# A change to a kernel

A Trainium2 kernel in Tile. Each change is traced through the code before it is run; then its result is given, and at the end why.

## The inputs

From the reference program:

~~~python
D_MODEL = 1024
BATCH = 1
SEQ = 1024
DEPTH = 2
MEM_LEN = 256
EPS = 1e-6
GLA_HEADS = 4
GLA_DV = 96
GLA_DK = 48
GLA_QK = GLA_HEADS * GLA_DK
GLA_WIDTH = GLA_HEADS * GLA_DV
GLA_GATE_RANK = 16
GLA_TAU = 16.0
GLA_CHUNK = 64
CONV_WIDTH = 256
CONV_K = 3
MLA_HEADS = 6
MLA_NOPE = 64
MLA_ROPE = 32
MLA_V = 64
MLA_Q_RANK = 256
MLA_KV_RANK = 256
MLA_WIDTH = MLA_HEADS * MLA_V
ROPE_BASE = 10000.0
Q_BLOCK = 128
D_MIX = GLA_WIDTH + CONV_WIDTH + MLA_WIDTH
MEM_HEADS = 4
MEM_HEAD_DIM = 128
MEM_INNER = MEM_HEADS * MEM_HEAD_DIM
IN_SPLITS = (GLA_QK, GLA_QK, GLA_WIDTH, GLA_GATE_RANK, GLA_WIDTH,
             CONV_WIDTH, CONV_WIDTH, CONV_WIDTH, CONV_WIDTH,
             MLA_Q_RANK, MLA_KV_RANK, MLA_ROPE, MLA_WIDTH)
IN_WIDTH = sum(IN_SPLITS)
kernel_name = 'hybrid_gla_shortconv_mla_memory_trunk'
_drawn_inputs = setup_inputs
def setup_inputs(seed: int = 0) -> dict:
    key = jax.random.key(seed)
    ks = jax.random.split(key, 24)
    f32 = jnp.float32
    def dense(k, fan_in, fan_out):
        return jax.random.normal(k, (DEPTH, fan_in, fan_out), f32) * (fan_in ** -0.5)
    def gain(k, n):
        return 1.0 + 0.02 * jax.random.normal(k, (DEPTH, n), f32)
    x = jax.random.normal(ks[0], (BATCH, SEQ, D_MODEL), f32)
    mem = jax.random.normal(ks[1], (BATCH, MEM_LEN, D_MODEL), f32)
    offset = jax.random.randint(ks[2], (BATCH, 1), 0, 1024, dtype=jnp.int32)
    positions = jnp.arange(SEQ, dtype=jnp.int32)[None, :] + offset
    return {
        'x': x,
        'mem': mem,
        'positions': positions,
        'norm_mix': gain(ks[3], D_MODEL),
        'w_in': dense(ks[4], D_MODEL, IN_WIDTH),
        'gla_w_gate': dense(ks[5], GLA_GATE_RANK, GLA_QK),
        'gla_b_gate': 0.02 * jax.random.normal(ks[6], (DEPTH, GLA_QK), f32),
        'gla_norm': gain(ks[7], GLA_DV),
        'conv_w': jax.random.normal(ks[8], (DEPTH, CONV_K, CONV_WIDTH), f32) * (CONV_K ** -0.5),
        'mla_q_norm': gain(ks[9], MLA_Q_RANK),
        'mla_w_uq': dense(ks[10], MLA_Q_RANK, MLA_HEADS * (MLA_NOPE + MLA_ROPE)),
        'mla_kv_norm': gain(ks[11], MLA_KV_RANK),
        'mla_w_ukv': dense(ks[12], MLA_KV_RANK, MLA_HEADS * (MLA_NOPE + MLA_V)),
        'w_out': dense(ks[13], D_MIX, D_MODEL),
        'norm_xattn': gain(ks[14], D_MODEL),
        'norm_mem': gain(ks[15], D_MODEL),
        'mem_wq': dense(ks[16], D_MODEL, MEM_INNER),
        'mem_wk': dense(ks[17], D_MODEL, MEM_INNER),
        'mem_wv': dense(ks[18], D_MODEL, MEM_INNER),
        'mem_wo': dense(ks[19], MEM_INNER, D_MODEL),
        'norm_final': 1.0 + 0.02 * jax.random.normal(ks[20], (D_MODEL,), f32),
    }
def setup_inputs(seed=0):
    import zlib
    import numpy as np
    out = dict(_drawn_inputs(seed))
    spreads = {}
    factors = {'gla_b_gate': 8.0,
     'gla_norm': 5.538,
     'mla_q_norm': 8.0,
     'mla_kv_norm': 8.0,
     'norm_xattn': 8.0,
     'norm_mem': 8.0,
     'norm_final': 2.95}
    for name, (base, spread) in spreads.items():
        noise = np.random.default_rng([zlib.crc32(name.encode()), seed]).standard_normal(out[name].shape)
        drawn = base * np.exp(spread * noise) if base else spread * noise
        out[name] = __import__('jax').numpy.asarray(drawn.astype(out[name].dtype))
    for name, factor in factors.items():
        out[name] = (out[name] * factor).astype(out[name].dtype)
    return out
~~~

## The kernel

This version passes the check below. Parts that the changes do not touch are left out, as marked.

~~~python
import math
from contextlib import ExitStack
import numpy as np
import concourse.bass as bass
import concourse.tile as tile
from concourse import mybir
from concourse._compat import with_exitstack
F32 = mybir.dt.float32
F32R = mybir.dt.float32r
I32 = mybir.dt.int32
U32 = mybir.dt.uint32
AF = mybir.ActivationFunctionType
ALU = mybir.AluOpType
AX = mybir.AxisListType
P = 128
D = 1024
S = 1024
NT = S // P
KT = D // P
DEPTH = 2
MEM = 256
EPS = 1e-6
DK = 48
DV = 96
CH = 64
TAU = 16.0
HEADS = 6
MHEADS = 4
SCALE = 1.0 / math.sqrt(96)
XSCALE = 1.0 / math.sqrt(128)
NWIN = 25
NEG = -1e30
def weave(*gens):
    live = [[g, n, 0.0] for g, n in gens]
    while live:
        for item in list(live):
            item[2] += item[1]
            while item[2] >= 1.0:
                item[2] -= 1.0
                try:
                    next(item[0])
                except StopIteration:
                    live.remove(item)
                    break
def chain(*gens):
    for g in gens:
        yield from g
def run(g):
    for _ in g:
        pass
BUFS = {"s": 60, "p": 9, "pt": 4, "tq": 1}
BANKS = {"mm": 1, "S": 4, "t": 2, "v": 1}
PAIR = {
# ... lines 54 to 58 left out
ON_VECTOR = {
    "win": (3,), "acc": (0, 2), "conv": (0, 2), "gla": (1, 3), "q": (0,), "mla": (0, 2),
    "sp": (0, 2), "wk": (0, 2), "wv": (0, 2), "wq": (0, 2),
}
class Sink:
    def __init__(self, k, name):
        self.k, self.name, self.t = k, name, [None, None]
    def tile(self, c):
        self.t[c] = self.k.g(f"{self.name}_{c}")
        return self.t[c]
    def done(self, c):
        pass
class GateSink(Sink):
    def __init__(self, k, dram, name):
        super().__init__(k, name)
        self.dram = dram
    def tile(self, c):
        self.t[c] = self.k.g(f"{self.name}_{c}", tag="pt")
        return self.t[c]
    def done(self, c):
        self.k.silu(self.t[c], f"{self.name}s_{c}")
        self.k.nc.sync.dma_start(self.dram[c], self.t[c])
PAIRS = ((20, 21), (18, 19), (10, 11), (13, 12), (14, 15), (17, 16))
class Trunk:
    def __init__(self, ctx, tc, A, depth=DEPTH, dbg=None):
        self.tc = tc
        self.nc = tc.nc
        self.A = A
        self.depth = depth
        self.dbg = dbg or {}
        self.cp = ctx.enter_context(tc.tile_pool(name="cp", bufs=1))
        self.sp = ctx.enter_context(tc.tile_pool(name="sp", bufs=1))
        self.wp = ctx.enter_context(tc.tile_pool(name="wp", bufs=1))
        self.mp = ctx.enter_context(tc.tile_pool(name="mp", bufs=1))
        self.dp = ctx.enter_context(tc.tile_pool(name="dp", bufs=1, space=bass.MemoryType.DRAM))
        self.pp = ctx.enter_context(tc.tile_pool(name="pp", bufs=1, space=bass.MemoryType.PSUM))
    def g(self, name, dtype=F32, tag="s", shape=None):
        return self.sp.tile(shape or [P, 512], dtype, tag=tag, bufs=BUFS[tag], name=name)
    def g2(self, name, dtype=F32, tag="s"):
        return [self.g(f"{name}_{c}", dtype, tag) for c in range(2)]
    def parts(self, name):
        return self.g2(name + "_h", F32R), self.g2(name + "_l", F32R)
    def psum(self, tag, name, shape=None):
        return self.pp.tile(shape or [P, 512], F32, tag=tag, bufs=BANKS[tag], name=name)
    def small(self, name, n=4):
        return self.mp.tile([P, n], F32, tag="small", bufs=16, name=name)
    def wraw(self, ap, shape, name):
        raw = self.wp.tile(shape, F32, tag="wr", bufs=4, name=name + "_r")
        self.nc.sync.dma_start(raw, ap)
        return raw
    def wsplit(self, raw, shape, name, eng=None, pin=False):
        hi = self.wp.tile(shape, F32R, tag="w", bufs=6, name=name + "_h")
        lo = self.wp.tile(shape, F32R, tag="w", bufs=6, name=name + "_l")
        ins = self.nc.scalar.copy(hi, raw)
        if pin:
            self.tc.keep_in_program_order(ins)
        n = shape[1]
        step = max(1, n // 2)
        for a in range(0, n, step):
            b = slice(a, a + step)
            self.sub(eng or self.nc.gpsimd, lo[:, b], raw[:, b], hi[:, b])
        return hi, lo
    def wload(self, ap, shape, name, eng=None):
        return self.wsplit(self.wraw(ap, shape, name), shape, name, eng)
    def wtile(self, ap, name, k=KT, eng=None):
        hi, lo = self.wload(ap.rearrange("p (k c) -> p k c", k=k), [P, k, ap.shape[1] // k], name, eng)
        return lambda kk: (hi[:, kk, :], lo[:, kk, :])
    def pick(self, what, n):
        return self.nc.vector if n % 4 in ON_VECTOR[what] else self.nc.gpsimd
    def sub(self, eng, lo, src, hi):
        eng.tensor_tensor(lo, src, hi.bitcast(F32), op=ALU.subtract)
    def mul(self, eng, out, a, b):
        eng.tensor_tensor(out, a, b, op=ALU.mult)
    def split(self, hi, lo, src, g=None, eng=None):
        nc = self.nc
        eng = eng or nc.vector
        if g is None:
            nc.scalar.copy(hi, src)
            self.sub(eng, lo, src, hi)
        else:
            nc.scalar.activation(hi, src, AF.Copy, scale=g)
            nc.vector.scalar_tensor_tensor(lo, src, g, hi.bitcast(F32), op0=ALU.mult, op1=ALU.subtract)
    def setup(self):
        nc, A, cp = self.nc, self.A, self.cp
        nc.scalar.preload_act_table_set("natural_log_exp_and_others")
        self.ident = cp.tile([P, P], F32, name="ident")
# ... lines 145 to 147 left out
        self.ones = cp.tile([P, P], F32R, name="ones")
        nc.vector.tensor_copy(self.ones, one)
        self.eps = cp.tile([P, 1], F32, name="eps")
        nc.vector.memset(self.eps, EPS)
        self.gains = cp.tile([P, A["gains"].shape[1]], F32, name="gains")
        nc.sync.dma_start(self.gains, A["gains"])
        self.ngbias = cp.tile([P, 2 * DEPTH], F32, name="ngbias")
    def setup2(self):
        nc, A, cp = self.nc, self.A, self.cp
        self.tri = cp.tile([P, P], F32, name="tri")
        nc.sync.dma_start(self.tri, A["c_tri"])
        self.gmask = cp.tile([P, P], F32, name="gmask")
# ... lines 160 to 162 left out
        self.cmask = cp.tile([P, 256], mybir.dt.bfloat16, name="cmask")
# ... lines 164 to 166 left out
        self.dup = cp.tile([P, P], F32R, name="dup")
# ... lines 168 to 172 left out
        for i in range(2):
            a = cp.tile([P, 2 * P], F32, name=f"atb{i}")
            nc.gpsimd.memset(a, 0.0)
            self.atb.append(a)
        self.atn = 0
    def gain(self, l, what, i=0):
        off = GOFF[(l, what)] + i
        return self.gains[:, off : off + 1]
    def rope_args(self):
        nc, A, cp = self.nc, self.A, self.cp
        self.te = cp.tile([P, S], F32, name="te")
        self.to = cp.tile([P, S], F32, name="to")
# ... lines 185 to 212 left out
    def rope_tables(self):
        nc = self.nc
        for c in range(2):
            cs = slice(c * 512, c * 512 + 512)
            src = self.ang[64 * c : 64 * c + 64]
            nc.scalar.activation(self.te[64:128, cs], src, AF.Sin)
            nc.scalar.activation(self.to[0:64, cs], src, AF.Sin)
        ins = nc.scalar.preload_act_table_set("natural_log_exp_and_others")
        self.tc.keep_in_program_order(ins)
    def rstd_half(self, acc, out, n, name, scale=None, tag="mm"):
        nc = self.nc
        ps = self.psum(tag, f"{name}_ms")
        hi, lo = self.g(f"{name}_ah", F32R, "pt"), self.g(f"{name}_al", F32R, "pt")
        self.split(hi, lo, acc)
        nc.tensor.matmul(ps, self.ones, hi, start=True, stop=False)
        nc.tensor.matmul(ps, self.ones, lo, start=False, stop=True)
        nc.scalar.activation(out, ps, AF.Ln, scale=1.0 / n, bias=self.eps)
        nc.scalar.activation(out, out, AF.Exp, scale=-0.5)
        if scale is not None:
            nc.vector.tensor_scalar(out, out, scale, None, op0=ALU.mult)
    def begin_stream(self, l, what):
        self.xn = []
        self.acc = None
        self.norm_of = (l, what)
    def absorb(self, m, ht, c, name, src=None, acc_eng=None, tag="pt"):
        nc = self.nc
        l, what = self.norm_of
        if c == 0:
            self.xn.append(([None, None], [None, None]))
            if m == 0:
                self.acc = self.g2(f"{name}_acc", tag="p")
        for i, n in enumerate("hl"):
            self.xn[m][i][c] = self.g(f"{name}_x{m}_{n}{c}", F32R)
        xh, xl = self.xn[m]
        s = ht if src is None else src
        self.split(xh[c], xl[c], s, self.gain(l, what, m))
        if m == 0:
            nc.scalar.activation(self.acc[c], s, AF.Square)
        else:
            sq = self.g(f"{name}_sq{m}_{c}", tag=tag)
            nc.scalar.activation(sq, s, AF.Square)
            (acc_eng or self.pick("acc", m)).tensor_tensor(
                self.acc[c], self.acc[c], sq, op=ALU.add
            )
        nc.sync.dma_start(self.hd[m][c], ht)
    def mm3(self, ps, a, b, first, last, **k):
        nc = self.nc
        nc.tensor.matmul(ps, a[0], b[0], start=first, stop=False, **k)
        nc.tensor.matmul(ps, a[0], b[1], start=False, stop=False, **k)
        nc.tensor.matmul(ps, a[1], b[0], start=False, stop=last, **k)
    def proj(self, ps, w, xs, c):
        n = len(xs)
        for k in range(n):
            xh, xl = xs[k]
            self.mm3(ps, w(k), (xh[c], xl[c]), k == 0, k == n - 1)
    def prelude(self):
        nc, A = self.nc, self.A
        self.hd = [[self.dp.tile([P, 512], F32, name=f"hd{m}_{c}") for c in range(2)] for m in range(KT)]
        xt = [None] * NT
        def load(c, f):
            for t in range(4 * c, 4 * c + 4):
                if f == 0:
                    xt[t] = [None, None]
                xt[t][f] = self.g(f"x{t}_{f}")
                nc.sync.dma_start(xt[t][f], A["x"][t * P : (t + 1) * P, f * 512 : f * 512 + 512])
        shape = [P, KT, P]
        def first(i):
            return self.wraw(A["w_in"][0, i].rearrange("p (k c) -> p k c", k=KT), shape, f"win0_{i}")
        def split(i):
            hi, lo = self.wsplit(raws[i], shape, f"win0_{i}", pin=True)
            self.first.append(lambda k: (hi[:, k, :], lo[:, k, :]))
# ... lines 284 to 308 left out
    def mem_prelude(self):
        nc, A = self.nc, self.A
        self.memd = [self.dp.tile([P, 2, MEM], F32, name=f"memd{g}") for g in range(4)]
        ms = []
        for t in range(2):
            s = self.g2(f"mem{t}")
            r = self.small(f"memr{t}", 2)
            for f in range(2):
# ... lines 317 to 339 left out
    def win(self, l, i, name, dst, tags=("mm", "S")):
        if l == 0 and i < 3:
            w = self.first[i]
        else:
            w = self.wtile(self.A["w_in"][l, i], f"win{l}_{i}", eng=self.pick("win", i))
        for c in range(2):
            ps = self.psum(tags[c], f"{name}_ps{c}")
            self.proj(ps, w, self.x1, c)
            self.nc.vector.tensor_tensor(dst(c), ps, self.R[c], op=ALU.mult)
            yield
    def silu(self, g, name):
        nc = self.nc
        tmp = self.g(name, tag="pt")
        nc.scalar.activation(tmp, g, AF.Abs)
        nc.scalar.activation(tmp, tmp, AF.Exp, scale=-1.0)
        nc.scalar.activation(tmp, tmp, AF.Ln, bias=1.0)
        nc.vector.scalar_tensor_tensor(tmp, g, 0.0, tmp, op0=ALU.min, op1=ALU.subtract)
        nc.scalar.activation(tmp, tmp, AF.Exp)
        self.mul(nc.gpsimd, g, g, tmp)
    def gate(self, l, i, dram, name):
        gs = []
        def dst(c):
            gs.append(self.g(f"{name}_{c}", tag="pt"))
            return gs[-1]
        n = 0
        for _ in self.win(l, i, name, dst, PAIR[name[:2]]):
            self.silu(gs[n], f"{name}s_{n}")
            self.nc.sync.dma_start(dram[n], gs[n])
            n += 1
            yield
# ... lines 370 to 387 left out
    def s_parts(self, l, j):
        nc = self.nc
        self.Sp[j] = []
        for k in range(4):
            raw = self.g(f"sr{l}_{j}_{k}", tag="pt")
            nc.sync.dma_start(raw, self.sd[j][k])
            hi, lo = self.g(f"sh{l}_{j}_{k}", F32R), self.g(f"sl{l}_{j}_{k}", F32R)
            self.split(hi, lo, raw, eng=self.pick("sp", k))
            self.Sp[j].append((hi, lo))
            yield
    def prod(self, ps, w, xs, first):
        for k, x in enumerate(xs):
            self.mm3(ps, w(k), x, first and k == 0, k == len(xs) - 1, skip_group_check=True)
    def w_first(self, l, n):
# ... lines 402 to 414 left out
        w4 = self.wp.tile(sh, F32R, tag="w", bufs=6, name=f"w4_{l}_{n}")
# ... lines 416 to 418 left out
    def w_second(self, l, n, j):
# ... lines 420 to 422 left out
        r = self.wp.tile(sh, F32, tag="wr", bufs=4, name=f"w2r{l}_{n}_{j}")
# ... lines 424 to 431 left out
        hi = self.wp.tile(sh, F32R, tag="w", bufs=6, name=f"w2h{l}_{n}_{j}")
        lo = self.wp.tile(sh, F32R, tag="w", bufs=6, name=f"w2l{l}_{n}_{j}")
# ... lines 434 to 437 left out
    def wave1(self, l):
# ... lines 439 to 442 left out
        for n in range(len(PAIRS)):
# ... lines 444 to 461 left out
            nc.vector.tensor_tensor(s.tile(0), x, self.R[0], op=ALU.mult)
            s.done(0)
            yield
    def spilled(self, l, name, dram):
        t = self.g(name, tag="p")
        self.nc.sync.dma_start(t, dram)
        return t
    def wave2(self, l, pairs):
        nc = self.nc
        s2, s3 = self.Sp[1], self.Sp[2]
        w, x, p1 = {}, {}, {}
        def head(n):
            w[n] = self.w_second(l, n, 0)
            x[n] = self.psum(("S", "mm", "S", "t")[n % 4], f"vx{l}_{n}")
            p1[n] = self.spilled(l, f"q1_{l}_{n}", self.pd[n][0])
            self.prod(x[n], w[n][0], s2, True)
            u = self.g(f"u2_{l}_{n}", tag="pt")
            nc.vector.tensor_tensor(u, x[n], p1[n], op=ALU.add)
            nc.sync.dma_start(self.ud[n][0], u)
        head(pairs[0])
        yield
        for n in pairs:
            if n != pairs[-1]:
                head(n + 1)
                yield
            p4 = self.spilled(l, f"q4_{l}_{n}", self.pd[n][1])
            self.prod(x[n], w[n][1], s3, False)
            u = self.g(f"u3_{l}_{n}", tag="pt")
            nc.vector.tensor_tensor(u, x[n], p1[n], op=ALU.add)
            nc.sync.dma_start(self.ud[n][1], u)
            k = self.sink[PAIRS[n][0]]
            nc.gpsimd.tensor_tensor(k.tile(1), u, p4, op=ALU.add)
            k.done(1)
            yield
    def wave3(self, l, pairs):
        nc = self.nc
        s1, s4 = self.Sp[0], self.Sp[3]
        w, y = {}, {}
        def head(n):
            w[n] = self.w_second(l, n, 1)
            y[n] = self.psum(("S", "mm", "S", "t")[n % 4], f"vy{l}_{n}")
            u3 = self.spilled(l, f"v3_{l}_{n}", self.ud[n][1])
            self.prod(y[n], w[n][0], s1, True)
            k = self.sink[PAIRS[n][1]]
            nc.vector.tensor_tensor(k.tile(1), y[n], u3, op=ALU.add)
        head(pairs[0])
        yield
        for n in pairs:
            if n != pairs[-1]:
                head(n + 1)
                yield
            u2 = self.spilled(l, f"v2_{l}_{n}", self.ud[n][0])
            self.prod(y[n], w[n][1], s4, False)
            k = self.sink[PAIRS[n][1]]
            nc.vector.tensor_tensor(k.tile(0), y[n], u2, op=ALU.add)
            k.done(0)
            k.done(1)
            yield
            if n in self.after:
                yield from self.after[n]
    def sinks(self, l):
        self.sink = {}
        for j in range(2):
            self.sink[13 + 4 * j] = GateSink(self, self.cgd[j], f"cg{l}_{j}")
            for i in range(3):
                self.sink[10 + 4 * j + i] = Sink(self, f"c{i}{l}_{j}")
        for i in range(18, 22):
            self.sink[i] = Sink(self, f"lat{l}_{i}")
    def in_q(self, l, p, tags=("mm", "S")):
        self.gq[p] = self.g2(f"gq{l}_{p}")
        yield from self.win(l, 5 * p, f"gq{l}_{p}", lambda c: self.gq[p][c], tags)
    def in_k(self, l, p, tags=("mm", "S")):
        self.gk[p] = self.g2(f"gk{l}_{p}")
        yield from self.win(l, 5 * p + 1, f"gk{l}_{p}", lambda c: self.gk[p][c], tags)
    def in_v(self, l, f, tags=("mm", "S")):
        self.vf[f] = self.g2(f"vf{l}_{f}")
        yield from self.win(l, 2 + f, f"gv{l}_{f}", lambda c: self.vf[f][c], tags)
    def v_tokens(self, l):
        nc = self.nc
        for t in range(NT):
            ps = self.psum("t", f"gvt{l}_{t}")
            for f in range(3):
                nc.tensor.transpose(
                    ps[:, f * P : (f + 1) * P], self.vf[f][t // 4][:, (t % 4) * P : (t % 4 + 1) * P], self.ident
                )
            self.gv[t] = self.g(f"gv{l}_{t}", shape=[P, 384])
            nc.scalar.copy(self.gv[t], ps[:, :384])
            if t % 2 == 1:
                yield
    def gla_front(self, l, p):
        nc = self.nc
        bias = self.gain(l, "gbias", p)
        tot = self.mp.tile([P, 2 * NT], F32, tag="tot", bufs=2, name=f"tot{l}_{p}")
        dec = self.mp.tile([P, NT], F32, tag="dec", bufs=2, name=f"dec{l}_{p}")
        self.dec[p] = dec
        q0 = self.gq[p]
        q1 = self.g2(f"gq1_{l}_{p}")
        for c in range(2):
            a = self.g(f"gla_a{l}_{p}_{c}", tag="p")
# ... lines 561 to 593 left out
    def gla_start(self, l):
# ... lines 595 to 600 left out
        self.sub(nc.vector, self.wg[64:80], raw[64:80], self.wg[64:80])
        self.glr = self.g2(f"glr{l}", F32R)
        for c in range(2):
            z, q = self.glr[c], self.gq[0][c]
            nc.scalar.copy(z[0:80], q[0:80])
            self.sub(nc.vector, z[32:48], q[0:16], z[0:16])
            nc.scalar.copy(z[64:80], q[0:16])
        self.kr = self.g2(f"kr{l}")
        for c in range(2):
            for dst, (q, r) in enumerate(((0, 64), (1, 0), (1, 0), (0, 64))):
                nc.sync.dma_start(self.kr[c][dst * 16 : dst * 16 + 16], self.gq[q][c][r : r + 16])
    def gla_body(self, l, p):
        nc = self.nc
        q, k, dec = self.gq[p], self.gk[p], self.dec[p]
        Q = None
        st = None
        for t in range(NT):
            c = t // 4
            ts = slice((t % 4) * P, (t % 4 + 1) * P)
            if t % 4 == 0:
                ps = self.psum("t", f"kTps{l}_{p}_{t}")
                for j in range(4):
                    nc.tensor.transpose(ps[:, j * P : (j + 1) * P], k[c][:, j * P : (j + 1) * P], self.ident)
                kT = self.g(f"kT{l}_{p}_{t}", shape=[P, 4, P])
                nc.scalar.copy(kT, ps.rearrange("p (j c) -> p j c", j=4))
            gv = self.gv[t]
            pair = slice(2 * p * DV, 2 * (p + 1) * DV)
            at = self.psum("S", f"at{l}_{p}_{t}")
            for h in range(2):
                nc.tensor.matmul(at[:, h * P : (h + 1) * P], k[c][:, ts], q[h][c][:, ts], start=True, stop=True)
            ab = self.atb[self.atn % 2]
            self.atn += 1
            nc.vector.copy_predicated(
                ab.rearrange("p (h c) -> p h c", h=2),
                self.gmask.bitcast(U32).rearrange("p (o c) -> p o c", o=1).broadcast_to([P, 2, P]),
                at[:, : 2 * P].rearrange("p (h c) -> p h c", h=2),
            )
            if t % 2 == 0:
                osb = self.g(f"osb{l}_{p}_{t}", tag="p", shape=[P, 2, 192])
            o = self.psum("v", f"o{l}_{p}_{t}")
            for h in range(2):
                oc = slice(h * DV, (h + 1) * DV)
                nc.tensor.matmul(
                    o[:, oc], ab[:, h * P : (h + 1) * P], gv[:, (2 * p + h) * DV : (2 * p + h + 1) * DV],
                    start=True, stop=st is None, skip_group_check=True,
                )
                if st is not None:
                    nc.tensor.matmul(
                        o[:, oc], q[h][c][:, ts], st[:, oc], start=False, stop=True, skip_group_check=True,
                    )
            if t < NT - 1:
                u = self.psum("S", f"up{l}_{p}_{t}")
                nc.tensor.matmul(u[:, 0:192], kT[:, t % 4, :], gv[:, pair], start=True, stop=True)
                if Q is None:
                    Q = self.mp.tile([P, 192], F32, tag="Q", bufs=2, name=f"Q{l}_{p}")
                    nc.vector.tensor_copy(Q, u[:, 0:192])
                else:
                    nc.vector.scalar_tensor_tensor(
                        Q, Q, dec[:, t - 1 : t], u[:, 0:192], op0=ALU.mult, op1=ALU.add
                    )
                st = self.mp.tile([P, 192], F32, tag="st", bufs=3, name=f"st{l}_{p}_{t}")
                nc.scalar.activation(st, Q, AF.Copy, scale=dec[:, t : t + 1])
            nc.scalar.copy(osb[:, t % 2, :], o[:, 0:192])
            if t % 2 == 1:
                sq = self.g(f"osq{l}_{p}_{t}", tag="p", shape=[P, 2, 192])
                self.mul(nc.gpsimd, sq, osb, osb)
                ms = self.small(f"oms{l}_{p}_{t}", 4)
                nc.vector.tensor_reduce(ms, sq.rearrange("p t (h d) -> p (t h) d", d=DV), axis=AX.X, op=ALU.add)
                nc.scalar.activation(ms, ms, AF.Ln, scale=1.0 / DV, bias=self.eps)
                nc.scalar.activation(ms, ms, AF.Exp, scale=-0.5)
                for j in range(2):
                    tt = t - 1 + j
                    ov = self.gv[tt][:, 192 * p : 192 * p + 192]
                    nc.vector.tensor_tensor(
                        ov.rearrange("p (h d) -> p h d", d=DV), osb[:, j].rearrange("p (h d) -> p h d", d=DV),
                        ms[:, 2 * j : 2 * j + 2].rearrange("p (a o) -> p a o", o=1).broadcast_to([P, 2, DV]),
                        op=ALU.mult,
                    )
                    nc.sync.dma_start(self.god[tt][:, 192 * p : 192 * p + 192], ov)
                yield
    def gla_mix(self, l):
        nc = self.nc
        for j in range(2):
            hi, lo = self.parts(f"mix{l}_{3 + j}")
            for c in range(2):
                self.split(hi[c], lo[c], self.cy[j][c], eng=self.pick("conv", 2 * j + c))
            self.mix[3 + j] = (hi, lo)
            yield
        for c in range(2):
            go = []
            for j in range(4):
                go.append(self.g(f"go{l}_{c}_{j}", shape=[P, 384]))
                nc.sync.dma_start(go[j], self.god[4 * c + j])
            for f in range(3):
                if c == 0:
                    self.mix[f] = self.parts(f"mix{l}_{f}")
                hi, lo = self.mix[f]
                gt = self.g(f"ggl{l}_{f}_{c}", tag="p")
                nc.sync.dma_start(gt, self.ggd[f][c])
                ps = self.psum("t", f"gmps{l}_{f}_{c}")
                for j in range(4):
                    nc.tensor.transpose(ps[:, j * P : (j + 1) * P], go[j][:, f * P : (f + 1) * P], self.ident)
                nc.vector.scalar_tensor_tensor(gt, ps, self.gain(l, "gnorm", f), gt, op0=ALU.mult, op1=ALU.mult)
                self.split(hi[c], lo[c], gt, eng=self.pick("gla", f + c))
                yield
    def conv(self, l, j):
        nc = self.nc
        cc, ch, cb = (self.sink[10 + 4 * j + i].t for i in (0, 1, 2))
        y = self.g2(f"cy{l}_{j}")
        self.cy[j] = y
        w = [self.gain(l, "conv", 2 * k + j) for k in range(3)]
        for c in range(2):
            self.mul(nc.gpsimd, cc[c], cc[c], ch[c])
            nc.scalar.activation(y[c], cc[c], AF.Copy, scale=w[2])
            for s in (1, 2):
                nc.vector.scalar_tensor_tensor(
                    y[c][:, s:], cc[c][:, : 512 - s], w[2 - s], y[c][:, s:], op0=ALU.mult, op1=ALU.add
                )
                if c == 1:
                    nc.vector.scalar_tensor_tensor(
                        y[1][:, :s], cc[0][:, 512 - s :], w[2 - s], y[1][:, :s], op0=ALU.mult, op1=ALU.add
                    )
            yield
        for c in range(2):
            g = self.g(f"cgl{l}_{j}_{c}", tag="pt")
            nc.sync.dma_start(g, self.cgd[j][c])
            self.mul(nc.gpsimd, g, g, cb[c])
            self.mul(nc.gpsimd, y[c], y[c], g)
            yield
    def latent(self, l, what, base):
        nc = self.nc
        raw = [self.sink[base + i].t for i in range(2)]
        acc = self.g2(f"{what}acc{l}", tag="pt")
        for i in range(2):
            for c in range(2):
                if i == 0:
                    nc.scalar.activation(acc[c], raw[i][c], AF.Square)
                else:
                    sq = self.g(f"{what}sq{l}_{c}", tag="pt")
                    nc.scalar.activation(sq, raw[i][c], AF.Square)
                    nc.vector.tensor_tensor(acc[c], acc[c], sq, op=ALU.add)
        yield
        parts = [self.parts(f"{what}p{l}_{i}") for i in range(2)]
        setattr(self, what, parts)
        for c in range(2):
            self.rstd_half(acc[c], acc[c], 256, f"{what}{l}_{c}", tag="S")
            for i in range(2):
                hi, lo = parts[i]
                nc.vector.tensor_tensor(raw[i][c], raw[i][c], acc[c], op=ALU.mult)
                self.split(hi[c], lo[c], raw[i][c], self.gain(l, what, i))
        yield
    def krope(self, l):
        nc = self.nc
        for c in range(2):
            kr = self.kr[c]
            cs = slice(c * 512, c * 512 + 512)
            nc.vector.tensor_tensor(kr[0:64], kr[0:64], self.to[0:64, cs], op=ALU.mult)
            ps = self.psum("t", f"yps{l}_{c}")
            parts = self.g(f"krp{l}_{c}", F32R, "pt")
            nc.scalar.copy(parts[0:64], kr[0:64])
            self.sub(nc.vector, parts[64:128], kr[0:64], parts[0:64])
            nc.tensor.matmul(ps, self.dup, parts, start=True, stop=True)
            yh = self.g(f"yh{l}_{c}", F32R, "pt")
            yl = self.g(f"yl{l}_{c}", F32R, "pt")
            nc.scalar.activation(yh, ps, AF.Copy, scale=SCALE)
            nc.vector.scalar_tensor_tensor(yl, ps, SCALE, yh.bitcast(F32), op0=ALU.mult, op1=ALU.subtract)
            for i, t in enumerate((yh, yl)):
                nc.sync.dma_start(self.yd[i][c], t.bitcast(F32))
            yield
    def mla_w(self, l, i):
        hi, lo = self.wload(
            self.A["w_lat"][l, i].rearrange("p (k c) -> p k c", k=2), [P, 2, 384], f"wlat{l}_{i}"
        )
        return lambda k, a, b: (hi[:, k, a:b], lo[:, k, a:b])
    def mla_v(self, l):
        nc = self.nc
        wv = self.mla_w(l, 3)
        self.V = []
        for t in range(NT):
            ts = slice((t % 4) * P, (t % 4 + 1) * P)
            ps = self.psum(("mm", "v", "S")[t % 3], f"Vps{l}_{t}")
            for k in range(2):
                a = tuple(x[t // 4][:, ts] for x in self.ckv[k])
                self.mm3(ps[:, :384], a, wv(k, 0, 384), k == 0, k == 1)
            self.V.append(self.g(f"V{l}_{t}", shape=[P, 384]))
            nc.scalar.copy(self.V[t], ps[:, :384])
            yield
    def mla_k(self, l, p):
        nc = self.nc
        ks = [self.parts(f"k{l}_{2 * p + h}") for h in range(2)]
        for c in range(2):
            ps = self.psum("v" if p else "S", f"kps{l}_{p}_{c}")
            self.proj(ps, lambda k: self.wkn(k, p * P, (p + 1) * P), self.ckv, c)
            for h in range(2):
                hs = slice(64 * h, 64 * h + 64)
                kh, kl = ks[h]
                nc.scalar.activation(kh[c][hs], ps[hs], AF.Copy, scale=SCALE)
                nc.vector.scalar_tensor_tensor(
                    kl[c][hs], ps[hs], SCALE, kh[c][hs].bitcast(F32), op0=ALU.mult, op1=ALU.subtract
                )
                ys = slice(64 - 64 * h, 128 - 64 * h)
                for i in range(2):
                    nc.sync.dma_start(ks[h][i][c][ys].bitcast(F32), self.yd[i][c][ys])
            yield
        self.kp[2 * p], self.kp[2 * p + 1] = ks
    def mla_q(self, l, h):
        nc = self.nc
        qs = self.parts(f"q{l}_{h}")
        self.qp[h] = qs
        if h % 3 == 0:
            self.wuq = self.mla_w(l, h // 3)
        w = self.wuq
        j = h % 3
        tab = self.te if h % 2 == 0 else self.to
        for c in range(2):
            cs = slice(c * 512, c * 512 + 512)
            ps = self.psum("v" if c and h in (3, 5) else "S", f"qps{l}_{h}_{c}")
            self.proj(ps, lambda k: w(k, j * P, (j + 1) * P), self.cq, c)
            tq = self.g(f"tq{l}_{h}_{c}", tag="tq")
            nc.vector.tensor_tensor(tq, ps, tab[:, cs], op=ALU.mult)
            self.split(qs[0][c], qs[1][c], tq, eng=self.pick("q", 2 * (h % 2) + c))
            yield
    def mla_rows(self, l, h, ip):
        nc = self.nc
        qp, kp = self.qp[h], self.kp[h]
        prob = []
        for i in (2 * ip, 2 * ip + 1):
            width = (i + 1) * P
            qs = slice((i % 4) * P, (i % 4 + 1) * P)
            a = (qp[0][i // 4][:, qs], qp[1][i // 4][:, qs])
            nb = (width + 511) // 512
            nm = self.small(f"nm{l}_{h}_{i}", 2)
            sps = []
            for b in range(nb):
                w = min(512, width - b * 512)
                ps = self.psum("S", f"s{l}_{h}_{i}_{b}")
                self.mm3(ps[:, :w], a, (kp[0][b][:, :w], kp[1][b][:, :w]), True, True)
                if b == nb - 1:
                    nc.vector.tensor_tensor(ps[:, w - P : w], ps[:, w - P : w], self.tri, op=ALU.add)
                nc.vector.tensor_reduce(nm[:, b : b + 1], ps[:, :w], axis=AX.X, op=ALU.max, negate=True)
                sps.append((ps, w))
            sm = self.small(f"sm{l}_{h}_{i}", 2)
            if nb == 2:
                nc.vector.tensor_tensor(nm[:, 0:1], nm[:, 0:1], nm[:, 1:2], op=ALU.min)
            pr = []
            for b, (ps, w) in enumerate(sps):
                x = self.g(f"p{l}_{h}_{i}_{b}", tag="p")
                nc.scalar.activation(x[:, :w], ps[:, :w], AF.Exp, bias=nm[:, 0:1], accum_out=sm[:, b : b + 1])
                pr.append(x)
            if nb == 2:
                nc.vector.tensor_tensor(sm[:, 0:1], sm[:, 0:1], sm[:, 1:2], op=ALU.add)
            nc.vector.reciprocal(sm[:, 0:1], sm[:, 0:1])
            for b, (ps, w) in enumerate(sps):
                nc.gpsimd.tensor_scalar(
                    pr[b][:, :w], pr[b][:, :w], sm[:, 0:1], 1.0, op0=ALU.mult, op1=ALU.mult
                )
            prob.append(pr)
            yield
        self.prob[(h, ip)] = prob
    def mla_tail(self, l, h, ip):
        nc = self.nc
        p, hh = h // 2, h % 2
        nk = 2 * ip + 2
# ... lines 864 to 899 left out
        if hh == 0:
            self.tq = self.mp.tile([P, 256], F32, tag="avt", bufs=2, name=f"avt{l}_{p}_{ip}")
# ... lines 902 to 912 left out
    def mla_pair_begin(self, l, p):
        nc = self.nc
        self.mgp = self.g2(f"mgl{l}_{p}")
        for c in range(2):
            nc.sync.dma_start(self.mgp[c], self.mgd[p][c])
        self.mix[5 + p] = self.parts(f"mix{l}_{5 + p}")
    def mla_qk(self, l, p):
        yield from self.mla_k(l, p)
        for h in (2 * p, 2 * p + 1):
            yield from self.mla_q(l, h)
    def mla(self, l):
# ... lines 924 to 928 left out
        gm = self.gla_mix(l)
        next(vg)
        yield from self.mla_rows(l, *units[0])
        nxt = None
        for n, (h, ip) in enumerate(units):
# ... lines 934 to 945 left out
            if nxt is not None:
                for _ in range(2):
                    if next(nxt, "end") == "end":
                        nxt = None
                        break
            yield from self.mla_tail(l, h, ip)
            if n >= 18:
                next(gm, None)
        yield from gm
    def res_in(self, m, name):
        hr = self.g2(f"{name}{m}", tag="p")
        for c in range(2):
            self.nc.sync.dma_start(hr[c], self.hd[m][c])
        return hr
    def out_tile(self, m, w, xs, name, tags):
        nc = self.nc
        hr = self.res_in(m, name + "r")
        for c in range(2):
            ps = self.psum(tags[c], f"{name}_ps{m}_{c}")
            self.proj(ps, w, xs, c)
            nc.vector.tensor_tensor(hr[c], ps, hr[c], op=ALU.add)
            self.absorb(m, hr[c], c, name)
            yield
    def out_proj(self, l):
        self.begin_stream(l, "xattn")
        for m in range(KT):
            w = self.wtile(self.A["w_out"][l, m], f"wout{l}_{m}")
            yield from self.out_tile(m, w, self.mix, f"op{l}", PAIR["op"])
# ... lines 974 to 1010 left out
    def x_q(self, l, h):
        nc = self.nc
        w = self.wtile(self.A["w_mem"][l, 8 + h], f"wq{l}_{h}", eng=self.pick("wq", h))
        qs = self.parts(f"xq{l}_{h}")
        self.xq[h] = qs
        for c in range(2):
            ps = self.psum(PAIR["xq" if h else "xq0"][c], f"xqps{l}_{h}_{c}")
            self.proj(ps, w, self.x2, c)
            tq = self.g(f"xtq{l}_{h}_{c}", tag="tq")
            nc.vector.tensor_tensor(tq, ps, self.R[c], op=ALU.mult)
            self.split(qs[0][c], qs[1][c], tq)
            yield
# ... lines 1023 to 1045 left out
        pt = self.psum("t", f"xpt{l}_{h}_{c}_{tp}")
# ... lines 1047 to 1069 left out
    def x_heads(self, l, after=iter(())):
        self.prob = {}
        units = [(h, c, tp) for h in range(MHEADS) for c in range(2) for tp in range(2)]
        nxt = chain(*(self.x_q(l, h) for h in range(1, MHEADS)))
        yield from self.x_rows(l, *units[0])
        yield from self.x_rows(l, *units[1])
        for n, u in enumerate(units):
            if n % 2 == 0:
                next(nxt, None)
            if n + 2 < len(units):
                yield from self.x_rows(l, *units[n + 2])
            if n == len(units) - 3:
                next(after, None)
            yield from self.x_tail(l, *u)
    def x_out(self, l):
        self.begin_stream(l + 1, "mix")
        for m in range(KT):
            if m % 2 == 0:
                hi, lo = self.wload(
                    self.A["w_mem"][l, 12 + m // 2].rearrange("p (k c) -> p k c", k=8), [P, 8, P], f"wo{l}_{m}"
                )
            w = lambda k: (hi[:, (m % 2) * 4 + k, :], lo[:, (m % 2) * 4 + k, :])
            yield from self.out_tile(m, w, self.ot, f"xo{l}", PAIR["xo"])
    def x_final(self, l, out):
        nc = self.nc
        nf = self.g2("nf")
        for c in range(2):
            nc.sync.dma_start(nf[c], self.A["norm_final"][:, c * 512 : c * 512 + 512].broadcast_to([P, 512]))
        hs = []
        for m in range(KT):
            s = self.g2(f"hf{m}")
            for c in range(2):
                nc.sync.dma_start(s[c], self.hd[m][c])
            hs.append(s)
        w = []
        for nh in range(2):
            for g in range(2):
                if nh == 0:
                    f = self.wtile(self.A["w_mem"][l, 12 + g], f"wof_{nh}_{g}", k=2)
                    w += [f(0), f(1)]
                    continue
                for j in range(2):
                    raw = self.g(f"wof_r{g}_{j}")
                    nc.sync.dma_start(raw, self.A["w_mem"][l, 14 + g][:, j * 512 : j * 512 + 512])
                    hi, lo = self.g(f"wof_h{g}_{j}", F32R), self.g(f"wof_l{g}_{j}", F32R)
                    self.split(hi, lo, raw, eng=nc.gpsimd)
                    w.append((hi, lo))
        yield
        for t in range(NT):
            c = t // 4
            ts = slice((t % 4) * P, (t % 4 + 1) * P)
            r = self.small(f"fr{t}", 2)
            pss = [self.psum(PAIR["fin"][nh] if t % 3 == 2 else "S", f"fps{t}_{nh}") for nh in range(2)]
            for nh, ps in enumerate(pss):
                for j in range(4):
                    nc.tensor.matmul(
                        ps[:, j * P : (j + 1) * P], hs[nh * 4 + j][c][:, ts], self.ident, is_transpose=True,
                        start=(j == 0), stop=False, skip_group_check=True,
                    )
            for ks in (range(3), range(3, 4)) if t == 0 else (range(4),):
                for nh, ps in enumerate(pss):
                    for k in ks:
                        a = tuple(x[c][:, ts] for x in self.ot[k])
                        self.mm3(ps, a, w[nh * 4 + k], False, k == 3, skip_group_check=True)
                if t == 0 and ks[0] == 0:
                    yield
            for nh, ps in enumerate(pss):
                sq = self.g(f"fsq{t}_{nh}", tag="pt")
                nc.scalar.activation(sq, ps, AF.Square, accum_out=r[:, nh : nh + 1])
            nc.vector.tensor_tensor(r[:, 0:1], r[:, 0:1], r[:, 1:2], op=ALU.add)
            nc.scalar.activation(r[:, 0:1], r[:, 0:1], AF.Ln, scale=1.0 / D, bias=self.eps)
            nc.scalar.activation(r[:, 0:1], r[:, 0:1], AF.Exp, scale=-0.5)
            for nh, ps in enumerate(pss):
                y = self.g(f"fh{t}_{nh}", tag="p")
                nc.vector.scalar_tensor_tensor(y, ps, r[:, 0:1], nf[nh], op0=ALU.mult, op1=ALU.mult)
                nc.sync.dma_start(out[t * P : (t + 1) * P, nh * 512 : nh * 512 + 512], y)
            yield
    def dump(self, key):
        if key in self.dbg:
            for m in range(KT):
                for c in range(2):
                    self.nc.sync.dma_start(
                        self.dbg[key][m * P : (m + 1) * P, c * 512 : c * 512 + 512], self.hd[m][c]
                    )
    def dram(self, name, n, shape):
        return [self.dp.tile(shape, F32, name=f"{name}{i}") for i in range(n)]
    def go(self, out):
        tc = self.tc
        self.mgd = [self.dram(f"mgd{i}_", 2, [P, 512]) for i in range(3)]
        self.ggd = [self.dram(f"ggd{i}_", 2, [P, 512]) for i in range(3)]
        self.cgd = [self.dram(f"cgd{i}_", 2, [P, 512]) for i in range(2)]
        self.sd = [self.dram(f"sd{j}_", 4, [P, 512]) for j in range(4)]
        self.pd = [self.dram(f"pd{n}_", 2, [P, 512]) for n in range(len(PAIRS))]
        self.ud = [self.dram(f"ud{n}_", 2, [P, 512]) for n in range(len(PAIRS))]
        self.wtd = self.dram("wtd", len(PAIRS), [P, KT, P])
        self.god = self.dram("god", NT, [P, 384])
        self.yd = [self.dram(f"yd{i}_", 2, [P, 512]) for i in range(2)]
        self.setup()
        self.prelude()
        self.setup2()
        self.layers(out)
    def layers(self, out):
        for l in range(self.depth):
            self.x1 = self.xn
            self.mix = [None] * KT
            self.cy = [None] * 2
            self.gq, self.gk = [None, None], [None, None]
            self.R = self.acc
            for c in range(2):
                self.rstd_half(self.acc[c], self.R[c], D, f"n1_{l}_{c}", tag="t")
            self.vf = [None] * 3
            self.gv = [None] * NT
            head = [self.in_q(l, 0, ("S", "S")), self.in_k(l, 0, ("S", "S")), self.in_v(l, 0, ("mm", "v"))]
            weave(*((g, 1) for g in head))
            run(self.in_q(l, 1, PAIR["q1"]))
            if l == 0:
                run(self.mem_prelude())
            run(self.in_k(l, 1, PAIR["k1"]))
            if l == 0:
                self.rope_args()
            self.gla_start(l)
            self.sinks(l)
            self.Sp = [None] * 4
            gates = [self.gate(l, 22 + i, self.mgd[i], f"mg{l}_{i}") for i in range(3)]
            gates += [self.gate(l, 7 + i, self.ggd[i], f"gg{l}_{i}") for i in range(3)]
            values = chain(*(self.in_v(l, f, PAIR["gv"]) for f in (1, 2)), gates[0])
            weave((values, 0.75), (chain(self.gla_front(l, 0), self.gla_front(l, 1)), 1))
            vt = self.v_tokens(l)
            next(vt)
            next(gates[1])
            run(vt)
            sides = self.a_side(l)
            first = self.wave1(l)
            fill = chain(*gates[1:])
            parts = chain(self.s_parts(l, 1), self.s_parts(l, 2))
            bodies = [self.gla_body(l, 0), self.gla_body(l, 1)]
            for r in range(4):
                for b in bodies:
                    next(b, None)
                    next(sides, None)
                    if r > 1:
                        next(parts, None)
                        next(parts, None)
                    for _ in range(2):
                        if next(fill, 0) == 0:
                            next(first, None)
                            next(first, None)
            for b in bodies:
                run(b)
            run(sides)
            weave((first, 1), (parts, 1))
            if l == 0:
                self.rope_tables()
            self.kp = [None] * HEADS
            self.qp = [None] * HEADS
            self.after = {
                1: chain(self.latent(l, "ckv", 20), self.latent(l, "cq", 18)),
                3: self.conv(l, 0),
            }
            weave((self.wave2(l, (0, 1)), 1), (chain(self.s_parts(l, 0), self.s_parts(l, 3)), 2))
            run(self.wave3(l, (0, 1)))
            rest = self.wave2(l, (2, 3, 4, 5))
            for _ in range(6):
                next(rest)
            self.wkn = self.mla_w(l, 2)
            run(self.krope(l))
            run(rest)
            third = self.wave3(l, (2, 3, 4, 5))
            weave((third, 1), (self.mla_k(l, 0), 0.25))
            run(self.conv(l, 1))
            run(self.mla(l))
            run(self.out_proj(l))
            self.dump(f"mix{l}")
            self.x2 = self.xn
            self.R = self.acc
            for c in range(2):
                self.rstd_half(self.acc[c], self.R[c], D, f"n2_{l}_{c}", scale=XSCALE, tag="t")
            self.xq = [None] * MHEADS
            self.ot = [None] * MHEADS
            mem_kv = self.mem_kv(l)
            next(mem_kv)
            run(self.x_q(l, 0))
            run(mem_kv)
            last = l == self.depth - 1 == DEPTH - 1
            out_gen = self.x_final(l, out) if last else self.x_out(l)
            run(self.x_heads(l, out_gen if last else iter(())))
            run(out_gen)
            if not last:
                self.dump(f"xat{l}")
@with_exitstack
def tile_trunk(ctx: ExitStack, tc: tile.TileContext, A, out, depth=DEPTH, dbg=None):
    Trunk(ctx, tc, A, depth, dbg).go(out)
def _gain_layout():
    off, n = {}, 0
    for l in range(DEPTH):
        for what, k in (
            ("mix", 8), ("xattn", 8), ("mem", 8), ("cq", 2), ("ckv", 2),
            ("conv", 6), ("gbias", 2), ("gqs", 2), ("gnorm", 3),
        ):
            off[(l, what)] = n
            n += k
    off["rope"] = n
    n += 4
    return off, n
GOFF, NGAIN = _gain_layout()
def _reduction():
    def pieces(c, bits, count):
        out = []
        for i in range(count - 1):
            e = math.floor(math.log2(c)) - bits + 1
            p = math.floor(c / 2.0**e) * 2.0**e
            out.append(p)
            c -= p
        out.append(float(np.float32(c)))
        return out
    from fractions import Fraction
    two_pi_hi = 2 * math.pi
    steps = []
    big = two_pi_hi * 4096
    steps.append((float(np.float32(1 / big)), pieces(big, 6, 7)))
    steps.append((float(np.float32(1 / two_pi_hi)), pieces(two_pi_hi, 11, 4)))
    return steps
RED = _reduction()
def _columns():
    o = {}
    acc = 0
    for name, n in (
        ("gq", 192), ("gk", 192), ("gv", 384), ("glr", 16), ("ggate", 384), ("cc", 256), ("cb", 256),
        ("ch", 256), ("cgate", 256), ("cq", 256), ("ckv", 256), ("kr", 32), ("mgate", 384),
    ):
        o[name] = list(range(acc, acc + n))
        acc += n
    z16 = [-1] * 16
    slots = {("gq", 0): o["glr"], ("gq", 1): o["kr"][:16], ("gq", 2): o["kr"][16:]}
    tiles = []
    for p in range(2):
        for w in ("gq", "gk"):
            cols = []
            for h in (2 * p, 2 * p + 1):
                cols += slots.get((w, h), z16) + o[w][h * DK : (h + 1) * DK]
            tiles.append(cols)
        if p == 0:
            tiles += [o["gv"][j * P : (j + 1) * P] for j in range(3)]
    tiles += [o["ggate"][j * P : (j + 1) * P] for j in range(3)]
    for j in range(2):
        for w in ("cc", "ch", "cb", "cgate"):
            tiles.append(o[w][j * P : (j + 1) * P])
    for w in ("cq", "ckv", "mgate"):
        for j in range(len(o[w]) // P):
            tiles.append(o[w][j * P : (j + 1) * P])
    return tiles
def _take(w, cols):
    cols = np.asarray(cols)
    out = np.zeros((w.shape[0], len(cols)), w.dtype)
    out[:, cols >= 0] = w[:, cols[cols >= 0]]
    return out
def _ktile(w):
    k, n = w.shape
    return w.reshape(k // P, P, n).transpose(1, 0, 2).reshape(P, -1)
def layout(i):
    f = lambda n: np.asarray(i[n])
    tiles = _columns()
    w_in = f("w_in")
    a = {}
    wi = np.zeros((DEPTH, NWIN, P, 1024), w_in.dtype)
    for l in range(DEPTH):
        wi[l] = np.stack([_ktile(_take(w_in[l], c)) for c in tiles])
    a["w_in"] = wi
    uq, ukv = f("mla_w_uq"), f("mla_w_ukv")
    lat = []
    for l in range(DEPTH):
        q = []
        for h in range(HEADS):
            c = list(range(h * 96, h * 96 + 96))
            nope, x1, x2 = c[:64], c[64:80], c[80:96]
            q += nope + x1 + x2 + x2 + x1 if h % 2 == 0 else x1 + x2 + x2 + x1 + nope
        kn = [h * 128 + d for h in range(HEADS) for d in range(64)]
        v = [h * 128 + 64 + d for h in range(HEADS) for d in range(64)]
        lat.append(
            np.stack([_ktile(uq[l][:, q[:384]]), _ktile(uq[l][:, q[384:]]), _ktile(ukv[l][:, kn]), _ktile(ukv[l][:, v])])
        )
    a["w_lat"] = np.stack(lat)
    wo = f("w_out")
    a["w_out"] = np.stack([np.stack([_ktile(wo[l][:, m * P : (m + 1) * P]) for m in range(KT)]) for l in range(DEPTH)])
    mem = []
    for l in range(DEPTH):
        b = [_ktile(f("mem_wk")[l][:, h * P : (h + 1) * P]) for h in range(MHEADS)]
        b += [_ktile(f("mem_wv")[l][g * 256 : (g + 1) * 256]) for g in range(4)]
        b += [_ktile(f("mem_wq")[l][:, h * P : (h + 1) * P]) for h in range(MHEADS)]
        w = f("mem_wo")[l]
        if l < DEPTH - 1:
            for m in range(0, KT, 2):
                b.append(np.concatenate([_ktile(w[:, (m + j) * P : (m + j + 1) * P]) for j in range(2)], axis=1))
        else:
# ... lines 1364 to 1381 left out
    for l in range(DEPTH):
        def put(what, cols):
            o = GOFF[(l, what)]
            g[:, o : o + cols.shape[1]] = cols
        put("mix", f("norm_mix")[l].reshape(8, P).T)
        put("xattn", f("norm_xattn")[l].reshape(8, P).T)
        put("mem", f("norm_mem")[l].reshape(8, P).T)
        put("cq", f("mla_q_norm")[l].reshape(2, P).T)
        put("ckv", f("mla_kv_norm")[l].reshape(2, P).T)
        put("conv", f("conv_w")[l].reshape(6, P).T)
        put("gbias", gb[l].T)
# ... lines 1393 to 1422 left out
def kernel(**inputs):
# ... lines 1424 to 1427 left out
    for name, v in layout(inputs).items():
        arrays[f"in_{name}"] = v
        A[name] = nc.dram_tensor(f"in_{name}", v.shape, mybir.dt.from_np(v.dtype), kind="ExternalInput").ap()
    out = nc.dram_tensor("out_0", (S, D), F32, kind="ExternalOutput").ap()
# ... lines 1432 to 1436 left out
~~~

## The check

Each version is built for the chip and then run in the instruction-level simulator with its race detector on. The run must end, and the outputs must be finite and agree with the reference within bounds. A version can fail by a data race, a semaphore race, a deadlock, NaN or inf, wrong values, a read of memory that it has not written, or a refusal by the build. The simulator fills memory that was never written with NaN and refuses most reads of bytes that still belong to an earlier tile. Tile gives a tile its slot at its first write; tiles of one tag take their slots in the order in which the code first writes them, while other ready work may be reordered; a deadlock over slots is found when the kernel is built.

## Change 1, to the kernel above

~~~diff
--- before.py
+++ after.py
@@ -1223,14 +1223,18 @@
             self.kp = [None] * HEADS
             self.qp = [None] * HEADS
             self.after = {
-                1: chain(self.latent(l, "ckv", 20), self.latent(l, "cq", 18)),
                 3: self.conv(l, 0),
             }
             weave((self.wave2(l, (0, 1)), 1), (chain(self.s_parts(l, 0), self.s_parts(l, 3)), 2))
             run(self.wave3(l, (0, 1)))
             rest = self.wave2(l, (2, 3, 4, 5))
-            for _ in range(6):
-                next(rest)
+            latents = [self.latent(l, "ckv", 20), self.latent(l, "cq", 18)]
+            for g in latents:
+                next(g)
+            for g in latents:
+                for _ in range(3):
+                    next(rest)
+                run(g)
             self.wkn = self.mla_w(l, 2)
             run(self.krope(l))
             run(rest)
~~~

### Trace

1. The diff, in order.
 - Entry `1: chain(self.latent(l, "ckv", 20), self.latent(l, "cq", 18))` leaves `self.after`; only key 3 remains. `wave3(l, (0, 1))` no longer runs a latent.
 - The loop of six `next(rest)` goes. Two `latent` generators are made; each gets one `next`, so both first halves are emitted back to back.
 - Then, per latent, three `next(rest)` and `run(g)`. Touched: tag "pt" (4 slots), "s", "p", "w", "wr", PSUM tags "S", "mm", "t"; names `self.ckv`, `self.cq`.

2. Is the data ready for the moved first halves? `raw = [self.sink[base + i].t for i in range(2)]` with base 20 and 18. `PAIRS[0]` is (20, 21) and `PAIRS[1]` is (18, 19). For pairs 0 and 1, `wave3` writes both halves of sinks 21 and 19; `wave2` writes half 1 of sinks 20 and 18. Half 0 comes from `s.tile(0)` in `wave1`, whose loop is partly left out, but `run(self.wave3(l, (0, 1)))` still stands before the new code, and the old latents ran at the end of that same wave. All the sources are written no later than before. Closed.

3. Are the results named before use? `setattr(self, what, parts)` runs in the second half. `self.ckv` is next used in `mla_k`, and `self.cq` in `mla_q`; both come after the two `run(g)` calls. Closed.

4. Count of `rest`: 3 + 3 = 6 steps, as before, followed by `run(rest)`. `wave2(l, (2, 3, 4, 5))` has one yield after `head(2)`, then head and body yields in turn, so six steps are available. The first step cannot be skipped or doubled. Closed.

5. The "pt" slots over the first half of ckv. `BUFS` gives "pt" 4. `acc = self.g2(f"{what}acc{l}", tag="pt")` makes two tiles. At i = 0, Square writes acc[0] and acc[1]: two slots. At i = 1, `sq = self.g(f"{what}sq{l}_{c}", tag="pt")` takes slots three and four; each is read by `nc.vector.tensor_tensor(acc[c], acc[c], sq, op=ALU.add)` and then released. At the yield, two slots are held: ckvacc 0 and 1.

6. The first half of cq follows with nothing between. At i = 0 it writes cqacc 0 and cqacc 1, taking the slots freed by the ckv squares. Held: ckvacc 0, ckvacc 1, cqacc 0, cqacc 1, which is all four. At i = 1, c = 0, the Square into cq's sq is the first write of a fifth "pt" tile.

7. Can one of the four come free before that write? The ckvacc tiles are still read in the second half: `self.rstd_half(acc[c], acc[c], 256, ...)` splits acc, overwrites it in place with Ln and Exp, and `nc.vector.tensor_tensor(raw[i][c], raw[i][c], acc[c], op=ALU.mult)` reads it last. A tile's release depends on all of its accessors, so ckvacc 0 is released only after that multiply. The cqacc tiles have the same accessors still later, and also wait on the add of the very sq in question.

8. Could the scheduler run ckv's second half ahead? `rstd_half` opens with `hi, lo = self.g(f"{name}_ah", F32R, "pt"), self.g(f"{name}_al", F32R, "pt")`. These are "pt" tiles whose first writes come after cq's sq in the code. First writes of one tag keep code order, so `_ah` cannot take a slot before cq's sq does. Even out of that order no slot would be free for it.

9. The cycle: cq's sq waits for ckvacc 0's slot; that slot waits for the multiply; the multiply waits for Ln, the ones-matmul and the split into `_ah`; `_ah` waits behind cq's sq. No other tile holds a "pt" slot that would come free: the four holders are exactly the accumulators. The previous order ran ckv to its end before cq began, so at most two accumulators were live beside two temporaries.

10. Remaining places. The `u2`/`u3` tiles in `wave2` are also "pt", written in the three steps before `run(g)`; they queue behind the same sq and free nothing. In PSUM, the latent's `tag="S"` now falls between vx tiles from "S", "mm" and "t"; "S" has 4 banks, and `x[n]` holds at most two at once here. No fault is seen there. The bodies of the partly omitted functions do not enter steps 5 to 9.

11. Forecast: the build should find a deadlock over the "pt" slots in layer 0, at the fifth tile, the first cq square. It follows from code order and four slots on every schedule, and is met before any simulation. No competing data fault was found.

Verdict before the run: it deadlocks (chance of passing: 3 in 100).

### Result

The version deadlocked.

~~~text
DeadlockException: Deadlock detected!
Tile cqsq0_0_2749 (needed by I-2750, InstActivation from kernel.py::740) is waiting for a slot of tag 'pt' of pool 'sp' (bufs=4); all of that tag's slots are held by ckvacc0_0_2735, ckvacc0_1_2736, cqacc0_0_2745, cqacc0_1_2746.
Tile w2h0_5_0_2924 (needed by I-2926, InstTensorCopy from kernel.py::434) is waiting for a slot of tag 'w' of pool 'wp' (bufs=6); all of that tag's slots are held by w2h0_2_0_2759, w2h0_3_0_2786, w2h0_4_0_2870, w2l0_2_0_2760, w2l0_3_0_2787, w2l0_4_0_2871.
Tile w2r0_4_1_3128 (needed by I-3129, InstDMACopy from kernel.py::430) is waiting for a slot of tag 'wr' of pool 'wp' (bufs=4); all of that tag's slots are held by w2r0_2_1_3062, w2r0_3_1_3087, w2r0_5_0_2920, wlat0_2_r_2985.
If the tiles on a line above must be live at the same time, raise bufs= for their tag or give some of them another tag.
  line 1436, in kernel: with tile.TileContext(nc, schedule_with_timeline_sim=True) as tc:
~~~

## Trying a fix

Steps 6 to 9 found it: cqsq0_0 is the fifth "pt" tile, and ckvacc0_0, ckvacc0_1, cqacc0_0 and cqacc0_1 hold all four slots. The "w" and "wr" lines follow from that block. The long-lived accumulators need another tag; "p" has nine slots.

~~~diff
--- before.py
+++ after.py
@@ -731,5 +731,5 @@
         nc = self.nc
         raw = [self.sink[base + i].t for i in range(2)]
-        acc = self.g2(f"{what}acc{l}", tag="pt")
+        acc = self.g2(f"{what}acc{l}", tag="p")
         for i in range(2):
             for c in range(2):
~~~

Only squares and split temporaries of the latents remain in "pt", and each comes free without a later latent half. In "p", four accumulators join at most p1[n], p1[n+1] and p4, seven of nine slots. No pool grows. The remaining risk is tag "s": all four Sp groups, the raw latents, the new parts and the sinks come to about 57 of 60, with left-out lines uncounted. Chance of passing: 89 in 100.

The patched version passed the check.

The pass confirms that moving the accumulators to "p" is enough and that no second deadlock or race shows; the patched version was not run on a chip. It cures the fault and keeps both first halves back to back, giving up only spare "p" slots. The run does not measure the forecast's seven of nine or its 57 of 60, and tying the "w" and "wr" lines to the block rests partly on the left-out body of `w_second`.

## Why change 1 failed

By the rule given with the check, tiles of one tag are first written in code order. So once the next tile of a tag finds every slot held, and the release of each of them needs that tile or a later one of the same tag, no slot ever comes free. Here all four slots were held in that way.

Before the change, `chain(self.latent(l, "ckv", 20), self.latent(l, "cq", 18))` protected these lines: in code order ckv finished before cq began, so its `_ah` and `_al` were written ahead of every cq tile.

On a chip. The build stops while the instructions are being ordered, so no program exists and nothing reaches a chip.

The trace in hindsight. Steps 5 to 8 decided it; steps 5, 6 and 8 hold, and step 7 holds for the two ckvacc tiles.

Step 7 is slightly off in "also wait on the add of the very sq in question": only cqacc 0 is added with that square; cqacc 1 is added with the second one, which is queued behind it. The cycle is unchanged.

The six steps of step 4 hold: `wave2` over four pairs yields eight times. Step 2 leaned on `wave1`, whose loop is partly left out. Step 10 did not name the "w" and "wr" waits, which the message also lists. The trace named no second fault, and the patched version met none.

To carry over. When a change starts several generators before finishing any, count the slots each holds across its yield, per tag, and add the next temporary that the code first writes under that tag. If that count exceeds the tag's slots and the holders are released only by work that itself needs a later tile of the tag, the build deadlocks.
